# A change to a kernel

A Trainium2 kernel in Tile. Each change is traced through the code before it is run; then its result is given, and at the end why.

## The inputs

From the reference program:

~~~python
D_MODEL = 1024
BATCH = 1
SEQ = 512
DEPTH = 2
GRID_W = 64
CTX_LEN = 256
HEAD_DIM = 64
ROPE_THETA = 10000.0
EPS = 1e-6
Q_BLOCK = 128
A_Q_HEADS = 8
A_KV_HEADS = 2
A_WIDTH = A_Q_HEADS * HEAD_DIM
A_KV_WIDTH = A_KV_HEADS * HEAD_DIM
B_WIDTH = D_MODEL // 2
B_WINDOWS = (2, 4, 8, 16)
B_GROUPS = len(B_WINDOWS)
B_GROUP_W = B_WIDTH // B_GROUPS
EVEN_IN = A_WIDTH + 2 * A_KV_WIDTH + B_WIDTH
EVEN_MIX = A_WIDTH + B_WIDTH
C_Q_HEADS = 16
C_KV_HEADS = 4
C_WIDTH = C_Q_HEADS * HEAD_DIM
C_KV_WIDTH = C_KV_HEADS * HEAD_DIM
ODD_IN = C_WIDTH + 2 * C_KV_WIDTH
WINDOW = 128
N_SIDE = WINDOW // Q_BLOCK
BAND_BLOCKS = 2 * N_SIDE + 1
BAND_LEN = BAND_BLOCKS * Q_BLOCK
FFN_HIDDEN = int(math.ceil(8 * D_MODEL / 3 / 256)) * 256
N_EVEN = (DEPTH + 1) // 2
N_ODD = DEPTH // 2
NORM_EPS = 1e-6
A_HEADS = 8
A_NOPE = 64
A_ROPE = 32
A_KV_RANK = 128
A_V_DIM = 64
A_SCALE = (A_NOPE + A_ROPE) ** -0.5
IDX_HEADS = 8
IDX_DIM = 64
TOPK_MAX = 256
B_HEADS = 4
B_QK_DIM = 64
C_HEADS = 16
def setup_inputs(seed=0):
    out = dict(first_inputs(seed))
    for name, value in second_inputs(seed + 1).items():
        if name != "x":
            out[name + "_2"] = value
    return out
def setup_inputs(seed=0):
    import zlib
    import numpy as np
    out = dict(_drawn_inputs(seed))
    spreads = {}
    factors = {'g_pre_mix': 2.685,
     'we_q_gain': 8.0,
     'we_k_gain': 8.0,
     'wo_sink': 64.0,
     'norm_mix_2': 6.447,
     'norm_ffn_2': 6.014,
     'norm_final_2': 8.096,
     'ev_kv_gain_2': 8.0,
     'ev_lambda_2': 7.579,
     'ev_subln_2': 8.0,
     'od_cmp_pe_2': 4.639}
    for name, (base, spread) in spreads.items():
        noise = np.random.default_rng([zlib.crc32(name.encode()), seed]).standard_normal(out[name].shape)
        drawn = base * np.exp(spread * noise) if base else spread * noise
        out[name] = __import__('jax').numpy.asarray(drawn.astype(out[name].dtype))
    for name, factor in factors.items():
        out[name] = (out[name] * factor).astype(out[name].dtype)
    return out
~~~

## The kernel

This version passes the check below. Parts that the changes do not touch are left out, as marked.

~~~python
import math
import numpy as np
import concourse.bass as bass
import concourse.tile as tile
from concourse import mybir
F32 = mybir.dt.float32
F32R = mybir.dt.float32r
BF16 = mybir.dt.bfloat16
I32 = mybir.dt.int32
AF = mybir.ActivationFunctionType
OP = mybir.AluOpType
AX = mybir.AxisListType
D = 1024
KT = 8
NF = 22
FPARTS = ((0, 8), (8, 16), (16, 22))
QPARTS = ((0, 4), (4, 8), (8, 12), (12, 16), (16, 22))
NEG = -1.0e30
EPS = 1e-6
def _rope_tables(pos, dim):
    inv = np.float32(10000.0) ** (-np.arange(0, dim, 2, dtype=np.float32) / np.float32(dim))
    ang = pos.astype(np.float32)[:, None] * inv[None, :].astype(np.float32)
    return np.cos(ang).astype(np.float32), np.sin(ang).astype(np.float32)
def _tok(t):
    return np.ascontiguousarray(t.reshape(4, 128, -1).transpose(1, 0, 2))
# ... lines 26 to 48 left out
        sel[w::32, w, :] = 1.0
    c["sel"] = sel
    pm = np.zeros((128, 4, 896), np.float32)
    s = np.arange(512)
    for g, w in enumerate((2, 4, 8, 16)):
        lo_ = np.clip(s - w // 2, 0, 512)
        hi_ = np.clip(s + w - w // 2, 0, 512)
        m = ((s[:, None] >= lo_[None, :]) & (s[:, None] < hi_[None, :])).astype(np.float64)
        m = m / (hi_ - lo_)[None, :] - np.eye(512)
        pm[:, g, 0:256] = m[0:128, 0:256]
        pm[:, g, 256:640] = m[128:256, 0:384]
        pm[:, g, 640:896] = m[384:512, 256:512]
    c["pool_m"] = pm
    valid = (31 + 16 * np.arange(32)[None, :] <= pos[:, None]) & (np.arange(32)[None, :] < 31)
    cm = np.where(valid, np.float32(0), np.float32(NEG))
    c["cmp_mask"] = _tok(cm)
    c["cmp_valid"] = _tok((pos >= 31).astype(np.float32)[:, None])
    return c
def _chunk(w, cols, ktr=4):
    w = w[:, cols] if not isinstance(cols, slice) else w[:, cols]
    n = w.shape[1]
    k = w.shape[0] // 128 // ktr
    return np.ascontiguousarray(w.reshape(k, ktr, 128, n).transpose(0, 2, 1, 3)).reshape(k, 128, ktr * n)
def _r(a, n):
    return np.arange(a, a + n)
def _cols(v):
    return np.ascontiguousarray(v.reshape(-1, 128).T)
def _ffn_layout(gate, up, down):
    g = gate.reshape(8, 128, NF, 128)
    u = up.reshape(8, 128, NF, 128)
    wi = np.stack([g, u], 3).transpose(2, 1, 0, 3, 4)
    wi = np.ascontiguousarray(wi).reshape(NF, 128, 2048)
    d = down.reshape(NF, 128, 2, 512).transpose(2, 1, 0, 3)
    return wi, np.ascontiguousarray(d)
def layout(i):
    o = dict(constants())
    o["x"] = i["x"][0]
    o["ctx"] = i["ctx"][0]
    o["c"] = np.stack([_cols(i["c"][0]), _cols(i["c_ctx"])], 2)
    o["w_mod"] = i["w_mod"]
    w = i["w_mod"][0, :, :2048].reshape(8, 128, 2, 8, 128)
    o["w_mod0"] = np.ascontiguousarray(w.transpose(3, 1, 0, 2, 4)).reshape(8, 128, 2048)
    o["b_mod0"] = np.stack([_cols(i["b_mod"][0, 1024 * v:1024 * v + 1024]) for v in range(2)], 1)
    b = np.zeros((2, 3, 128, 512), np.float32)
    gp = np.zeros((2, 2, 128, 512), np.float32)
    for l in range(2):
        for q in range(3):
            for j in range(4):
                b[l, q, 32 * j:32 * j + 2] = i["b_mod"][l, (4 * q + j) * 512:(4 * q + j + 1) * 512]
        for j in range(2):
            gp[l, 0, 32 * j:32 * j + 2] = i["g_post_mix"][l, j * 512:(j + 1) * 512]
            gp[l, 1, 64 + 32 * j:64 + 32 * j + 2] = i["g_post_ffn"][l, j * 512:(j + 1) * 512]
    o["b_mod"], o["g_post"] = b, gp
    o["g_pre"] = np.stack([_cols(i["g_pre_mix"][l]) for l in range(2)]
                          + [_cols(i["g_pre_ffn"][l]) for l in range(2)], 1)
    w = i["we_in"][0]
    for g in range(2):
        o[f"l0_in{g}"] = _chunk(w, np.concatenate([_r(256 * g, 256), _r(512 + 64 * g, 64), _r(640 + 64 * g, 64)]))
    o["l0_in2"] = _chunk(w, _r(768, 512))
    o["qk_gain"] = np.concatenate([np.tile(i["we_q_gain"][0], 4), i["we_k_gain"][0]])[None, :]
    o["we_pool"] = np.ascontiguousarray(i["we_pool"][0].transpose(1, 0, 2))
    o["we_pool_scale"] = _cols(i["we_pool_scale"][0])
    wo = i["we_out"][0]
    for h in range(2):
        o[f"l0_out{h}"] = _chunk(wo, _r(512 * h, 512))
    w = i["wo_in"][0]
    o["l1_kv"] = _chunk(w, _r(1024, 512))
    for g in range(4):
        o[f"l1_in{g}"] = _chunk(w, np.concatenate([_r(256 * g, 256), _r(1024 + 64 * g, 64), _r(1280 + 64 * g, 64)]))
    wo = i["wo_out"][0]
    for h in range(2):
        o[f"l1_out{h}"] = _chunk(wo, _r(512 * h, 512))
    o["sink"] = i["wo_sink"]
    for l in range(2):
        o[f"f{l}_in"], o[f"f{l}_out"] = _ffn_layout(i["w_ffn_in"][l][:, :2816], i["w_ffn_in"][l][:, 2816:],
                                                    i["w_ffn_out"][l])
    o["g_norm"] = np.stack([i["norm_mix_2"][0], i["norm_ffn_2"][0], i["norm_mix_2"][1], i["norm_ffn_2"][1]])
    o["g_final"] = i["norm_final_2"][None, :]
    w = i["ev_w_in_2"][0]
    o["l2_in0"] = _chunk(w, _r(928, 512))
    o["l2_in1"] = _chunk(w, np.concatenate([_r(1440, 64), _r(896, 32), _r(768, 128), _r(1504, 8)]))
    for g in range(2):
        o[f"l2_q{g}"] = _chunk(w, np.concatenate([_r(256 * g, 256), _r(512 + 128 * g, 128)]))
    for h in range(4):
        o[f"l2_d{h}"] = _chunk(w, np.concatenate([_r(1512 + 128 * h, 128), _r(2024 + 128 * h, 128),
                                                  _r(2536 + 128 * h, 128)]))
    o["kv_gain"] = i["ev_kv_gain_2"]
    uk = i["ev_w_uk_2"][0].transpose(1, 0, 2)
    o["w_uk"] = np.concatenate([uk, uk], 0)
    o["w_uv"] = np.ascontiguousarray(i["ev_w_uv_2"][0].transpose(1, 0, 2))
    o["lam"] = i["ev_lambda_2"][0].reshape(1, 256)
    o["subln"] = i["ev_subln_2"]
    for h in range(2):
        o[f"l2_out{h}"] = _chunk(i["ev_w_out_2"][0], _r(512 * h, 512))
    w = i["od_w_in_2"][0]
    o["l3_kc"] = _chunk(w, np.concatenate([_r(1024, 256), _r(2560, 48)]))
    o["l3_vc"] = _chunk(w, _r(1280, 256))
    for g in range(4):
        o[f"l3_in{g}"] = _chunk(w, np.concatenate([_r(256 * g, 256)] + [_r(b0 + 64 * g, 64)
                                                                       for b0 in (1536, 2048, 1792, 2304)]))
    wo = i["od_w_out_2"][0]
    for h in range(2):
        o[f"l3_out{h}"] = _chunk(wo, _r(512 * h, 512))
    o["cmp_pe"] = np.ascontiguousarray(i["od_cmp_pe_2"][0].reshape(2, 16, 128).transpose(2, 0, 1))
    o["cmp_w1"] = np.ascontiguousarray(i["od_cmp_w1_2"][0].reshape(2, 16, 128, 128).transpose(0, 2, 1, 3))
    w2 = i["od_cmp_w2_2"][0]
    o["cmp_w2"] = np.stack([w2[0], w2[0], w2[1]], 1)
    for l in range(2):
        o[f"f{2 + l}_in"], o[f"f{2 + l}_out"] = _ffn_layout(i["ffn_w_gate_2"][l], i["ffn_w_up_2"][l],
                                                            i["ffn_w_down_2"][l])
    return {k: np.ascontiguousarray(v) for k, v in o.items()}
class Halves:
    def __init__(self, tiles):
        self.tiles = tiles
    def __getitem__(self, at):
        p, k, tok = at
        if isinstance(k, slice):
            i = k.start // 4
            return self.tiles[i][p, k.start - 4 * i:k.stop - 4 * i, tok]
        return self.tiles[k // 4][p, k % 4, tok]
def emit(tc, a, out, layers=(0, 1, 2, 3), dbg=None):
    nc = tc.nc
    P = 128
    V, S, G, T = nc.vector, nc.scalar, nc.gpsimd, nc.tensor
    opened = []
    def open_pool(name, side=None):
        kw = {} if side is None else {"side": side}
        m = tc.tile_pool(name=name, bufs=1, reuse_waits="tile", **kw)
        p = m.__enter__()
        opened.append(m)
        return m, p
    def close(m):
        opened.remove(m)
        m.__exit__(None, None, None)
    mps = tc.tile_pool(name="psum", bufs=1, space=bass.MemoryType.PSUM)
    ps = mps.__enter__()
    opened.append(mps)
    _, cst = open_pool("cst")
    _, wp = open_pool("wp")
    _, sm = open_pool("sm")
    _, hp = open_pool("hp")
    turn = {"mm": 0, "s": 0, "pt": 0, "pv": 0}
    spare = ["mm"]
    banks = {"mm": 1, "s": 3, "pt": 2, "pv": 1}
    def bank(tag):
        k = tag
        if spare[0] == tag:
            turn[tag] += 1
            if turn[tag] % (banks[tag] + 1) == 0:
                k = "x"
        return ps.tile([P, 512], F32, tag=k, name=tag, bufs=banks.get(k, 1))
    def mm_tile():
        return bank("mm")
    def s_tile():
        return bank("s")
    def pt_tile():
        return bank("pt")
    def pv_tile():
        return bank("pv")
    def raw_tile():
        return wp.tile([P, 2048], F32, tag="raw", name="raw", bufs=2)
    def big():
        return wp.tile([P, D], F32, tag="big", name="big", bufs=2)
    def scratch(n):
        return wp.tile([P, D], BF16, tag="scr", name="scr", bufs=1)[:, :n]
    attn = [None]
    def t2():
        return wp.tile([P, 512], F32, tag="t2", name="t2", bufs=3)
    def col(n=1, tag="c", bufs=6, dt=F32):
        return sm.tile([P, 8], dt, tag=tag, name=tag, bufs=bufs)[:, :n]
    narrow = col
    def ts(tt, w=128):
        return slice(tt * w, tt * w + w)
    ident = cst.tile([P, P], F32, name="ident")
    nc.sync.dma_start(ident, a["ident"])
    identb = cst.tile([P, P], BF16, name="identb")
    V.tensor_copy(identb, ident)
    maskb = cst.tile([P, 2, P], BF16, name="maskb")
    UP, LO = maskb[:, 0, :], maskb[:, 1, :]
    mf = t2()
    nc.sync.dma_start(mf[:, :256], a["masks"].rearrange("p a b -> p (a b)"))
    V.tensor_copy(maskb, mf[:, :256].rearrange("p (a b) -> p a b", a=2))
    def copy(dst, src, scale=None):
        S.activation(dst, src, AF.Copy, **({} if scale is None else {"scale": scale}))
    def sub(dst, x, y):
        V.tensor_tensor(dst, x, y, OP.subtract)
    def split(hi, lo, src):
        copy(hi, src)
        sub(lo, src, hi)
    def rstd(ss, n, mult=1.0, eps=EPS):
        w = ss.shape[-1]
        def col(w, tag, bufs=6):
            if w <= 8:
                return narrow(w, tag, bufs)
            return sm.tile([P, 16], F32, tag=tag + "w", name=tag, bufs=1 + (tag == "nz"))[:, :w]
        v, z, t = col(w, "nv"), col(w, "nz", 8), col(w, "nt")
        f = 8192.0 ** 2 / mult ** 2
        V.tensor_scalar(v, ss, f / n, eps * f, op0=OP.mult, op1=OP.add)
        V.tensor_scalar(z.bitcast(I32), v.bitcast(I32), -0.5, 0x5F3759DF - 2 ** 31, op0=OP.mult, op1=OP.add)
        for c in (-3.0, -12.0, -768.0):
            if w == 1:
                V.scalar_tensor_tensor(t, v, z, z, op0=OP.mult, op1=OP.mult)
            else:
                V.tensor_tensor(t, z, z, OP.mult)
                V.tensor_tensor(t, t, v, OP.mult)
            z2 = col(w, "nz", 8)
            V.scalar_tensor_tensor(z2, t, c, z, op0=OP.add, op1=OP.mult)
            z = z2
        return z
    def unit(src, k, c, p=None, bufs=4):
        n = k * c
        p = wp if p is None else p
        hi = p.tile([P, 1024], F32R, tag="wh", name="wh", bufs=bufs)[:, :n].rearrange("p (k c) -> p k c", k=k)
        lo = p.tile([P, 1024], F32R, tag="wl", name="wl", bufs=bufs)[:, :n].rearrange("p (k c) -> p k c", k=k)
        split(hi, lo, src)
        return hi, lo
    def chunk(name, ncols, p=None):
        r = []
        for i in range(2):
            raw = raw_tile()
            nc.sync.dma_start(raw[:, :4 * ncols], a[name][i])
            v = raw[:, :4 * ncols].rearrange("p (k c) -> p k c", k=4)
            n = 4 if ncols <= 256 else 2
            for u in range(0, 4, n):
                hi, lo = unit(v[:, u:u + n, :], n, ncols, p)
                r += [(hi[:, k, :], lo[:, k, :]) for k in range(n)]
        return r
    def mm3(o, x, w, start, stop):
        T.matmul(o, x[0], w[0], start=start, stop=False)
        T.matmul(o, x[0], w[1], start=False, stop=False)
        T.matmul(o, x[1], w[0], start=False, stop=stop)
    def gemm_tok(o, h, tok, w):
        n = len(w)
        for kt in range(n):
            mm3(o, (h[0][:, kt, tok], h[1][:, kt, tok]), w[kt], kt == 0, kt == n - 1)
    def issue(mms, first=True, last=True):
        for k, (o, l, r) in enumerate(mms):
            T.matmul(o, l, r, start=first and k == 0, stop=last and k == len(mms) - 1, skip_group_check=True)
    def square_sum(x, n):
        ss = col()
        S.activation(scratch(n), x, AF.Square, accum_out=ss)
        return ss
    def to_h(xn, h, tok, evac):
        for half in range(2):
            pt = pt_tile()
            for j in range(4):
                T.transpose(pt[:, ts(j)], xn[:, ts(4 * half + j)], ident)
            evac(pt, slice(4 * half, 4 * half + 4))
    def prenorm(xt, h, tok, grow):
        r = rstd(square_sum(xt, D), D)
        xn = big()
        V.scalar_tensor_tensor(xn, xt, r, grow, op0=OP.mult, op1=OP.mult)
        def evac(pt, k):
            split(h[0][:, k, tok], h[1][:, k, tok], pt.rearrange("p (a b) -> p a b", a=4))
        to_h(xn, h, tok, evac)
    def prenorm_mod(xt, h, tok, gcol, scol):
        r = rstd(square_sum(xt, D), D)
        xn = big()
        V.tensor_scalar(xn, xt, r, None, op0=OP.mult)
        def evac(pt, k):
            ht = t2().rearrange("p (a b) -> p a b", a=4)
            for j in range(4):
                kk = k.start + j
                S.activation(ht[:, j, :], pt[:, ts(j)], AF.Identity, scale=gcol[:, kk:kk + 1],
                             bias=scol[:, kk:kk + 1])
            V.tensor_copy(h[0][:, k, tok], ht)
            sub(h[1][:, k, tok], ht, h[0][:, k, tok])
        to_h(xn, h, tok, evac)
    def g_row(name, k, p):
        g = p.tile([P, D], F32, tag="grow", name="grow", bufs=1)
        nc.sync.dma_start(g, a[name][k:k + 1].to_broadcast([P, D]))
        return g
    def new_h(p=None, n=512):
        p = hp if p is None else p
        return tuple(p.tile([P, KT, n], F32R, tag=f"h{x}", name=f"h{x}") for x in "hl")
    def out_last(l, hid, f0, fp, put, after, row, spare_unit=None):
        nk = len(hid)
        ws = []
        for half in range(2):
            w = []
            for k0 in range(0, nk, 4):
                m = min(4, nk - k0)
                raw = raw_tile()
                nc.sync.dma_start(raw[:, :m * 512], a[f"f{l}_out"][half, :, f0 + k0:f0 + k0 + m, :]
                                  .rearrange("p k c -> p (k c)"))
                v = raw[:, :m * 512].rearrange("p (k c) -> p k c", k=m)
                for u in range(0, m, 2):
                    if spare_unit and half and k0 + u:
                        p = spare_unit()
                        split(*p, v[:, u:u + 2, :])
                        w += [(p[0][:, k, :], p[1][:, k, :]) for k in range(2)]
                    elif half and k0 + u == nk - 2:
                        for j in range(2):
                            p = tuple(row(x) for x in "hl")
                            split(*p, v[:, u + j, :])
                            w.append(p)
                    else:
                        hi, lo = unit(v[:, u:u + 2, :], 2, 512, *((fp, 1) if half and k0 + u else ()))
                        w += [(hi[:, k, :], lo[:, k, :]) for k in range(2)]
            ws.append(w)
        for tt in range(4):
            for half in range(2):
                o = (mm_tile, s_tile)[half]()
                for k, w in enumerate(ws[half]):
                    mm3(o, (hid[k][0][:, ts(tt)], hid[k][1][:, ts(tt)]), w, k == 0, k == nk - 1)
                put(tt, half, o)
                if half == 1 and tt > 0:
                    after(tt - 1)
        after(3)
    def hidden(l, f, h, n, fp, dst):
        raw = raw_tile()
        nc.sync.dma_start(raw, a[f"f{l}_in"][f])
        v = raw.rearrange("p (k w c) -> p k w c", k=8, w=2)
        pg, pu = s_tile(), (pv_tile if n == 512 and f == 1 else s_tile)()
        ws = [unit(v[:, :, w, :], 8, 128) for w in range(2)]
        for tok in ((slice(0, 256), slice(256, 512)) if n == 512 and f < 2 else (slice(0, n),)):
            for o, (hi, lo) in ((pg, ws[0]), (pu, ws[1])):
                for kt in range(8):
                    T.matmul(o[:, tok], hi[:, kt, :], h[0][:, kt, tok], start=kt == 0, stop=False,
                             skip_group_check=True)
                    T.matmul(o[:, tok], hi[:, kt, :], h[1][:, kt, tok], start=False, stop=False,
                             skip_group_check=True)
                    T.matmul(o[:, tok], lo[:, kt, :], h[0][:, kt, tok], start=False, stop=kt == 7,
                             skip_group_check=True)
        S.activation(dst, pg[:, :n], AF.Tanh, scale=0.5)
        V.scalar_tensor_tensor(dst, dst, 1.0, pg[:, :n], op0=OP.add, op1=OP.mult)
        V.scalar_tensor_tensor(dst, dst, 0.5, pu[:, :n], op0=OP.mult, op1=OP.mult)
    def ffn(l, h, ntt, fp, put, pump=lambda: None, after=None):
        n = ntt * 128
        for part, (f0, f1) in enumerate(FPARTS):
            hid = []
            for f in range(f0, f1):
                t = fp.tile([P, n], F32, tag="t", name="t", bufs=3)
                hidden(l, f, h, n, fp, t)
                hh, hl = (fp.tile([P, n], F32R, tag=f"h{x}", name=f"h{x}", bufs=8) for x in "hl")
                split(hh, hl, t)
                hid.append((hh, hl))
                pump()
            nk = f1 - f0
            if part == len(FPARTS) - 1 and ntt == 4:
                out_last(l, hid, f0, fp, lambda tt, half, o: put(tt, half, part, o), after,
                         lambda x: fp.tile([P, 512], F32R, tag=f"h{x}", name=f"h{x}", bufs=8))
                return
            for half in range(2):
                acc = [mm_tile() if tt % 2 == 0 else s_tile() for tt in range(ntt)]
                units = []
                for k0 in range(0, nk, 4):
                    m = min(4, nk - k0)
                    raw = raw_tile()
                    nc.sync.dma_start(raw[:, :m * 512], a[f"f{l}_out"][half, :, f0 + k0:f0 + k0 + m, :]
                                      .rearrange("p k c -> p (k c)"))
                    v = raw[:, :m * 512].rearrange("p (k c) -> p k c", k=m)
                    units += [(k0 + u, min(2, m - u), v[:, u:min(u + 2, m), :]) for u in range(0, m, 2)]
                late = []
                for ui, (k0, m, src) in enumerate(units):
                    hi, lo = unit(src, m, 512)
                    steps = [(k0 + k, (hi[:, k, :], lo[:, k, :])) for k in range(m)]
                    if ui >= len(units) - 3:
                        late += steps
                        continue
                    for tt in range(ntt):
                        for k, w in steps:
                            mm3(acc[tt], (hid[k][0][:, ts(tt)], hid[k][1][:, ts(tt)]), w, k == 0, False)
                for tt in range(ntt):
                    for k, w in late:
                        mm3(acc[tt], (hid[k][0][:, ts(tt)], hid[k][1][:, ts(tt)]), w, k == 0, k == nk - 1)
                    put(tt, half, part, acc[tt])
                pump()
    def ffn7(l, h, fp, add, put, after, pump=lambda: None):
        def load(half, par, q0, tag, t=None):
            new = t is None
            if new:
                t = fp.tile([P, 2, 512], F32, tag=tag, name=tag, bufs=1 + (tag == "tw"))
            src = a[f"f{l}_out"][half, :, 2 * q0 + par:2 * q0 + par + 3:2, :]
            if new:
                nc.sync.dma_start(t, src)
            else:
                G.dma_start(t, src, accum_op=OP.add)
            return t
        for part, (f0, f1) in enumerate(QPARTS[:-1]):
            nq = (f1 - f0) // 2
            q0 = f0 // 2
            b11, b21, b22 = (load(h_, p_, q0, f"b{p_ + 1}{h_ + 1}") for h_, p_ in ((0, 0), (0, 1), (1, 1)))
            tw = load(0, 0, q0, "tw")
            load(1, 0, q0, "tw", tw)
            t3 = load(1, 0, q0, "tw")
            load(1, 1, q0, "tw", t3)
            def weights(src):
                return unit(src, nq, 512)
            hs = []
            for q in range(nq):
                tp = fp.tile([P, 2, 512], F32, tag="tp", name="tp", bufs=1)
                a11, a12, a21, a22 = tp[:, 0, :256], tp[:, 1, :256], tp[:, 0, 256:], tp[:, 1, 256:]
                s4 = fp.tile([P, 3, 256], F32, tag="s4", name="s4", bufs=1)
                hq = [fp.tile([P, 7, 256], F32R, tag=f"h{x}", name=f"h{x}", bufs=2) for x in "hl"]
                hs.append(hq)
                def parts(k, src):
                    split(hq[0][:, k, :], hq[1][:, k, :], src)
                hidden(l, f0 + 2 * q, h, 512, fp, tp[:, 0, :])
                pump()
                parts(0, a11)
                s3 = t2()[:, :256]
                sub(s3, a11, a21)
                parts(6, s3)
                if q == nq - 1:
                    ws = [weights(b11), weights(tw)]
                    load(1, 1, q0, "tw", tw)
# ... lines 456 to 462 left out
            X, Y, Z = [pt_tile(), pt_tile()], [mm_tile(), mm_tile()], [s_tile(), s_tile()]
            def run(acc, blk, w, qs, start):
                for i in range(2):
                    for q in qs:
                        x = [hs[q][c][:, blk, ts(i)] for c in range(2)]
                        for n, (c, u) in enumerate(((0, w[0]), (0, w[1]), (1, w[0]))):
                            T.matmul(acc[i], x[c], u[:, q, :], start=start and q == 0 and n == 0,
                                     stop=q == nq - 1 and n == 2, skip_group_check=True)
            seen = set()
            def out(acc, tt, half, sign):
                for i in range(2):
                    add(tt + i, half, part == 0 and (tt, half) not in seen, sign, acc[i])
                seen.add((tt, half))
# ... lines 476 to 498 left out
        for f in range(f0, f1):
            t = fp.tile([P, 2, 512], F32, tag="tp", name="t", bufs=1)[:, 0, :]
# ... lines 501 to 503 left out
            if j == 0:
                pool = [fp.tile([P, 3, 512], F32R, tag=f"h{x}", name=f"h{x}", bufs=2) for x in "hl"]
            hid.append(tuple(p[:, j, :] for p in pool))
            split(*hid[-1], t)
        def spare_unit():
            return tuple(fp.tile([P, 2, 512], F32R, tag=t, name="wo", bufs=n) for t, n in next(homes))
        out_last(l, hid, f0, fp, put, after, None, spare_unit)
    TILES = [(tt, half) for tt in range(4) for half in range(2)]
    def out_proj(names, otf, steps, op, put, both=True):
        w, last, o2 = {}, None, {}
        def parts(step):
# ... lines 515 to 519 left out
            o2[tt] = tuple(op.tile([P, KT, P], F32R, tag=f"o{x}", name="o", bufs=2) for x in "hl")
# ... lines 521 to 541 left out
    def rope(dst, src, nh, hd, tab, sub2=1, pool=False):
        b = attn[0].tile([P, 512], F32, tag="rb", name="rb", bufs=1)[:, :nh * hd]
        q = hd // (2 * sub2)
        def v3(t):
            return t.rearrange("p (h d) -> p h d", h=nh)
        def v5(t):
            return t.rearrange("p (h s r q) -> p h s r q", h=nh, s=sub2, r=2)
# ... lines 549 to 554 left out
    def dup(x, n):
        d = (big() if attn[0] is None else attn[0].tile([P, 512], F32, tag="dup", name="dup", bufs=2))[:, :128 * n]
        G.tensor_scalar(d.rearrange("p (n a w) -> p n a w", n=n, a=2),
                        x.rearrange("p (n w) -> p n w", n=n)[:, :, None, :].to_broadcast([P, n, 2, 64]),
                        1.0, None, op0=OP.mult)
        return d
    def q_stacks(pt, qs, nq, tok, scale=0.125):
        v = pt.rearrange("p (j t) -> p j t", t=P)[:, 0:nq // 2, :]
        for b in range(2):
            q, o = slice(64 * b, 64 * b + 64), slice(64 - 64 * b, 128 - 64 * b)
            copy(qs[q, b::2, tok], v[q], scale)
            V.scalar_tensor_tensor(qs[o, b::2, tok], v[q], scale, qs[q, b::2, tok], op0=OP.mult, op1=OP.subtract)
    def qk_stacks(r, nk, qs, ks, kl, tok):
        pt = pt_tile()
        for j in range(2):
            T.transpose(pt[:, ts(j)], r[:, ts(j)], ident)
        kk = dup(r[:, 256:256 + 64 * nk], nk)
        for j in range(nk):
            T.transpose(pt[:, ts(2 + j)], kk[:, ts(j)], ident)
        q_stacks(pt, qs, 4, tok)
        v = pt.rearrange("p (j t) -> p j t", t=P)[:, 2:2 + nk, :]
        split(ks[:, :, tok], kl[:, :, tok], v)
    def runs(bl):
        i = 0
        while i < len(bl):
            j = i + 1
            while j < len(bl) and bl[j][0] is bl[i][0] and bl[j][2] == bl[j - 1][2] + 128:
                j += 1
            yield i, j
            i = j
# ... lines 585 to 604 left out
    def softmax(banks, pp, pmax, pbufs, sink=None, gate=None, norm=True):
# ... lines 606 to 613 left out
        p = pp.tile([P, 128 * pmax], F32, tag="p", name="p", bufs=pbufs)
# ... lines 615 to 637 left out
    def softmax2(o, pp, pbufs, gate=None, norm=True):
        n = o.shape[-1]
        m, d, r = col(2, "m"), col(2, "d"), col(2, "r")
        V.tensor_reduce(m, o, AX.X, OP.max, negate=True)
        p = pp.tile([P, 512], F32, tag="p", name="p", bufs=pbufs)
# ... lines 643 to 653 left out
    def transpose_p(p, nblk, dst):
        for b0 in range(0, nblk, 4):
            n = min(4, nblk - b0)
            pt = pt_tile()
            for j in range(n):
                T.transpose(pt[:, ts(j)], p[:, ts(b0 + j)], ident)
            copy(dst[:, b0:b0 + n, :], pt[:, :n * 128].rearrange("p (b q) -> p b q", b=n))
    def pair_mm(pv, v, pt, first, last):
        for b in range(2):
            T.matmul(pv[64 * b:64 * b + 64, :], v, pt[:, b, :], start=first, stop=last, skip_group_check=True)
    def group_attn(qs, q0, branches, pp, nbmax, dst, pre=None, pbufs=4, ptbufs=3):
        pv = pv_tile()[:, :256]
        for pair in range(2):
# ... lines 667 to 671 left out
            if callable(branches):
                pt = pp.tile([P, nbmax, 2, P], F32, tag="pt", name="pt", bufs=ptbufs)
# ... lines 674 to 680 left out
            for bi, br in enumerate(branches):
                nblk = len(br["blocks"])
                pt = pp.tile([P, nbmax, 2, P], F32, tag="pt", name="pt", bufs=ptbufs)[:, :nblk]
# ... lines 684 to 693 left out
    def rope_table(p, name, hd):
        t = p.tile([P, 2, 4, hd], F32, name=name)
        nc.sync.dma_start(t, a[name])
        return t
    def causal(ks, kl, v, qt, diag=UP):
        return [(ks, kl, 128 * kt, diag if kt == qt else None, v(kt)) for kt in range(qt + 1)]
    def layer3(x, h):
        m3, p3 = open_pool("l3")
        otf = p3.tile([P, KT, 512], F32, name="otf")
        m3b, p3 = open_pool("l3b")
        gates = p3.tile([P, 4, 48], F32, name="gates")
        tab = rope_table(p3, "rope64", 64)
        kc = p3.tile([P, 4, 2, 32], F32R, name="kc")
        vc = p3.tile([32, 4, 64], F32, name="vc")
        cmask = p3.tile([P, 4, 32], BF16, name="cmask")
        cvalid = p3.tile([P, 4, 1], F32, name="cvalid")
# ... lines 710 to 712 left out
        small = pg.tile([P, 512], F32, tag="p", name="small", bufs=4)
# ... lines 714 to 719 left out
        pe32 = pg.tile([P, 4, 2, P], F32, tag="pt", name="pe32", bufs=3)
# ... lines 721 to 724 left out
        def rows(kv):
            n = (304, 256)[kv]
            tp = pg.tile([P, 4, 512], F32, tag="qs", name="tp", bufs=2)
# ... lines 728 to 748 left out
        def hidden(kv):
# ... lines 750 to 771 left out
            y = pg.tile([P, 4, 2, P], F32, tag="pt", name="y", bufs=3)
# ... lines 773 to 777 left out
        def compressed(kv):
            o = s_tile()
            if kv == 0:
                T.matmul(o[:, :128], w2[:, 0:2, :].rearrange("p a d -> p (a d)"), ys[0].rearrange("p g n -> p (g n)"), start=True, stop=True)
                split(kc[:, :, 0, :], kc[:, :, 1, :], o[:, :128].rearrange("p (g n) -> p g n", g=4))
            else:
                for g in range(4):
                    T.matmul(o[0:32, 64 * g:64 * g + 64], ys[1][:, g, :], w2[:, 2, :], start=True, stop=True)
                copy(vc, o[0:32, 0:256].rearrange("p (g d) -> p g d", g=4))
        def project(g):
            qs = pg.tile([P, 4, 512], F32R, tag="qs", name="qs", bufs=2)
            ks = pg.tile([P, 2, 512], F32R, tag="ks", name="ks", bufs=2)
            kl = pg.tile([P, 2, 512], F32R, tag="kl", name="kl", bufs=2)
            vt = pg.tile([P, 4, 2, 64], F32, tag="vt", name="vt", bufs=2)
# ... lines 792 to 814 left out
        def both(hh, qs, ks, kl, vt, qt, gate):
            n = 128 * qt + 128
            o = s_tile()[:, :2 * n].rearrange("p (b k) -> p b k", b=2)
            q = qs[:, hh, ts(qt)]
            issue([(o, q, ks[:, :, :n]), (o, q, kl[:, :, :n]),
                   (o[:, :, ts(qt)], identb, UP[:, None, :].to_broadcast([P, 2, P]))])
            p, _, _ = softmax2(o, pg, 4, gate[:, 3 * hh + 1:3 * hh + 3])
            return p, [vt[:, kt, b, :] for b in range(2) for kt in range(qt + 1)]
        for g in range(4):
# ... lines 824 to 827 left out
            for qt in range(4):
# ... lines 829 to 851 left out
                pch = pg.tile([32, 4, P], F32, tag="pc", name="pc", bufs=2)
# ... lines 853 to 865 left out
    A_SCALE = 96 ** -0.5
    def layer2(x, h):
        m2, p2 = open_pool("l2")
        otfb = p2.tile([P, 4, 512], F32, name="otfb")
        def otfa(dt, p=p2):
            return p.tile([P, 4, 512], dt, tag="otfa", name="otfa", bufs=1)
# ... lines 872 to 874 left out
        selm = p2.tile([P, 3, 512], BF16, name="selm")
        accs = [p2.tile([P, 128 * qt + 128], F32, name=f"acc{qt}") for qt in range(1, 4)]
        iw = p2.tile([P, 4, 8], F32, name="iw")
        krs = p2.tile([96, 512], F32R, name="krs")
        vk = p2.tile([P, 4, P], F32, name="vk")
        kvg = p2.tile([P, P], F32, name="kvg")
        sln = p2.tile([P, P], F32, name="sln")
        lam, nlam, sc, c0, sc2 = (p2.tile([P, 1], F32, name=f"lam{k}") for k in range(5))
        ck = p2.tile([P, 2, 512], F32R, name="ck")
# ... lines 884 to 897 left out
        V.tensor_scalar(sc, sc, 1.0, None, op0=OP.max)
# ... lines 899 to 903 left out
        iq = pd.tile([P, 4, 512], F32R, tag="k", name="iq", bufs=2)
        iqs = [iq[:, 0:2, :], iq[:, 2:4, :]] + [pd.tile([P, 2, 512], F32R, tag=t, name="iqs", bufs=2) for t in ("qs", "pt")]
        ik = pd.tile([P, 2, 512], F32R, tag="pt", name="ik", bufs=2)
        iks, ikl = ik[:, 0, :], ik[:, 1, :]
        def project(hd):
            qs = pd.tile([P, 2, 512], F32R, tag="qs", name="qs", bufs=2)
            k = pd.tile([P, 4, 512], F32R, tag="k", name="k", bufs=2)
            ks, kl = k[:, 0:2, :], k[:, 2:4, :]
            vt = pd.tile([P, 4, P], F32, tag="vt", name="vt", bufs=2)
# ... lines 913 to 939 left out
        for f0, hd, tb in ((0, 64, tab), (64, 32, tab32)):
            q = hd // 2
            b = attn[0].tile([P, 512], F32, tag="rb", name="rb", bufs=1)[:, :4 * hd].rearrange("p (t c) -> p t c", t=4)
# ... lines 943 to 979 left out
        for qt in range(1, 4):
            n = 128 * qt + 128
            acc = accs[qt - 1][:, :n]
            for hh in range(8):
                (o, _, _), = scores(iqs[hh // 2], hh % 2, 128 * qt, causal(iks, ikl, lambda kt: None, qt, None))
                r = pd.tile([P, 512], F32, tag="p", name="p", bufs=5)[:, :n]
# ... lines 986 to 993 left out
        def top():
            for qt in range(1, 4):
                n = 128 * qt + 128
                acc = accs[qt - 1][:, :n]
                for k in range(16):
                    m8 = col(8, "m4")
                    tc.keep_in_program_order(V.max(m8, acc))
                    tc.keep_in_program_order(V.match_replace(acc, m8, acc, -3.0e38))
                    if k == 15:
                        V.tensor_scalar(selm[:, qt - 1, :n], acc, -2.0e38, NEG, op0=OP.is_gt, op1=OP.mult)
                    yield
        topk = top()
        def finish(hd, ys, ss):
            ss2, rr = col(4, "ss", 16), col(4, "ss", 16)
            V.tensor_scalar(ss2, ss, sc2, None, op0=OP.mult)
            V.tensor_scalar(rr, rstd(ss2, 128, mult=1.0 - (0.8 - 0.6 * math.exp(0.0))), sc, None, op0=OP.mult)
            for qt in range(4):
                V.scalar_tensor_tensor(ys[:, ts(qt)], ys[:, ts(qt)], rr[:, qt:qt + 1], sln, op0=OP.mult, op1=OP.mult)
            pt = pt_tile()
            for qt in range(4):
                T.transpose(pt[:, ts(qt)], ys[:, ts(qt)], ident)
            copy(otfb[:, hd, :], pt)
        qn, qr = {}, {}
        def project_q(g):
# ... lines 1018 to 1020 left out
            else:
                qn[1] = [pd.tile([P, 2, 512], F32R, tag="qs", name="qn", bufs=2) for _ in range(2)]
            qr[g] = pd.tile([P, 4, 512], F32R, tag="k", name="qr", bufs=2)[0:96]
# ... lines 1024 to 1054 left out
        for hd in range(4):
# ... lines 1056 to 1061 left out
            ys = pd.tile([P, 512], F32, tag="ys", name="ys", bufs=2)
            ss = col(4, "ss", 16)
            for qt in range(4):
# ... lines 1065 to 1083 left out
                pt = pd.tile([P, 4, 2, P], F32, tag="pt", name="pt", bufs=2)[:, :, 0, :]
# ... lines 1085 to 1113 left out
        for q2 in range(2):
            for g in range(2):
                ol = [pd.tile([P, 2, 512], F32R, tag="qs", name="ol", bufs=2).rearrange("p a (b c) -> p (a b) c", b=2)
                      for c in "hl"]
                for qt in (2 * q2, 2 * q2 + 1):
                    n = 128 * qt + 128
                    pv = pv_tile()
                    for pair in range(2):
                        pt = pd.tile([P, 4, 2, P], F32, tag="pt", name="pt", bufs=2)[:, :qt + 1]
# ... lines 1123 to 1157 left out
    def add_half(x):
        def put(tt, half, o):
            V.tensor_tensor(x[tt][:, ts(half, 512)], x[tt][:, ts(half, 512)], o, OP.add)
        return put
    def finish2(l, x, m, otf, after):
        mo, po = open_pool("op")
        add = add_half(x)
        h = new_h()
        gr = g_row("g_norm", 2 * l - 3, po)
        def put(tt, half, o):
            add(tt, half, o)
            return (lambda: prenorm(x[tt], h, ts(tt), gr)) if half else None
# ... lines 1170 to 1173 left out
        def add7(tt, half, first, sign, o):
            d = x[tt][:, ts(half, 512)]
            V.tensor_tensor(d, d, o, OP.add if sign > 0 else OP.subtract)
        ffn7(l, h, fp, add7, add, after(x, fp))
        close(mf)
    def load_mods():
        cs = md.tile([P, KT, 32], F32, name="cs")
# ... lines 1181 to 1185 left out
        V.tensor_scalar(t, t, 0.5, 0.5, op0=OP.mult, op1=OP.add)
        V.tensor_tensor(cs[:, :, 0:2], t, c, OP.mult)
        gpre = md.tile([P, 4, KT], F32, name="gpre")
        nc.sync.dma_start(gpre, a["g_pre"])
        modc = [md.tile([P, 6, KT, 2], F32, name=f"modc{l}") for l in range(2)]
        gcols = [md.tile([P, 2, 2, KT], F32, name=f"gcol{l}") for l in range(2)]
        return cs, gpre, modc, gcols
    def mod_quad(l, q, acc, hold=8, pace=1, slot=raw_tile):
        cs, gpre, modc, gcols = mods
        row = t2() if q == 0 else md.tile([P, 512], F32, tag="row", name="row", bufs=2)
# ... lines 1196 to 1221 left out
    def gate_rows(l, k, who, p, bufs=2):
# ... lines 1223 to 1228 left out
        gg = p.tile([P, D], F32, tag="gg", name="gg", bufs=bufs)
# ... lines 1230 to 1235 left out
    def mod_cols(l, k, who):
        return mods[3][l][:, k, who, :], mods[2][l][:, 3 * k, :, who]
    def post_half(y, o, ss, gg, half, add=0):
        d = y[:, ts(half, 512)]
        if add:
            V.tensor_tensor(d, d, o, OP.add if add > 0 else OP.subtract)
            o = d
        S.activation(scratch(512), o, AF.Square, accum_out=ss[half])
        V.tensor_tensor(d, o, gg[:, ts(half, 512)], OP.mult)
    def post(x, y, ss, xin=None):
        s2 = col()
        V.tensor_tensor(s2, ss[0], ss[1], OP.add)
        V.scalar_tensor_tensor(x, y, rstd(s2, D), x if xin is None else xin, op0=OP.mult, op1=OP.add)
    def ffn_block1(l, h, x, fp, who, pump=lambda: None, after=None):
        y, gg = [], []
        ss = [[col(1, "ss", 16) for _ in range(2)] for _ in x]
        def put(tt, half, part, o):
            if not y:
                y.extend(fp.tile([P, D], F32, tag="y", name="y", bufs=len(x)) for _ in x)
# ... lines 1255 to 1266 left out
        def add7(tt, half, first, sign, o):
            if not y:
                y.extend(fp.tile([P, D], F32, tag="y", name="y", bufs=len(x)) for _ in x)
                gg.append(gate_rows(l, 1, who, fp, 1))
            d = y[tt][:, ts(half, 512)]
            if first:
                copy(d, o, None if sign > 0 else -1.0)
            else:
                V.tensor_tensor(d, d, o, OP.add if sign > 0 else OP.subtract)
        ffn7(l, h, fp, add7, lambda tt, half, o: put(tt, half, 2, o), after, pump)
    def layer0(after):
        h = new_h()
        m0, p0 = open_pool("l0")
        otfa = p0.tile([P, 4, 768], F32, name="otfa")
        mh, ph = open_pool("l0h")
        hc = new_h(ph, 256)
        qkg = ph.tile([P, 320], F32, name="qkg")
        psc = ph.tile([P, 4], F32, name="psc")
        tab = ph.tile([P, 2, 4, 64], F32, name="tab")
        mx, px = open_pool("l0x")
        xT = px.tile([P, KT, 768], F32, name="xT")
        raws = [px.tile([P, 1536], F32, name=f"raw{i}") for i in range(2)]
        bcol = px.tile([P, 2, KT], F32, name="bcol")
        cs, gpre, modc, gcols = mods
        HH = ((h, 0, 512), (hc, 512, 256))
        def load_x(tt):
            xt = big() if tt < 2 else px.tile([P, D], F32, name=f"xin{tt}")
            nc.sync.dma_start(xt, a["x"][ts(tt)] if tt < 4 else a["ctx"][ts(tt - 4)])
            return xt
        def norm_x(tt, xt, r):
            V.tensor_scalar(xt, xt, r, None, op0=OP.mult)
            for half in range(2):
                pt = pt_tile()
                for j in range(4):
                    T.transpose(pt[:, ts(j)], xt[:, ts(4 * half + j)], ident)
                (copy if half else V.tensor_copy)(xT[:, 4 * half:4 * half + 4, ts(tt)], pt.rearrange("p (a b) -> p a b", a=4))
        def load_mod(kt):
            raw = raw_tile() if kt % 3 else px.tile([P, 2048], F32, tag="mr", name="mr", bufs=1)
            nc.sync.dma_start(raw, a["w_mod0"][kt])
            return raw.rearrange("p (k c) -> p k c", k=8)
# ... lines 1307 to 1322 left out
        def operands(kt):
            for who, (hh, t0, n) in enumerate(HH):
                t = xT[:, kt, t0:t0 + n]
                V.tensor_scalar(t, t, gcols[0][:, 0, who, kt:kt + 1], modc[0][:, 0, kt, who:who + 1], op0=OP.mult,
                                op1=OP.add)
                split(hh[0][:, kt, :], hh[1][:, kt, :], t)
        def group():
            qs = pa.tile([P, 4, 768], F32R, tag="qs", name="qs", bufs=2)
            ks = pa.tile([P, 1, 768], F32R, tag="ks", name="ks", bufs=2)
            kl = pa.tile([P, 1, 768], F32R, tag="kl", name="kl", bufs=2)
            vt = pa.tile([P, 6, 64], F32, tag="vt", name="vt", bufs=2)
            return qs, ks, kl, vt
        def head_sums(o, ss):
            sq = big()[:, :320]
            S.activation(sq, o[:, :320], AF.Square)
            V.tensor_reduce(ss, sq.rearrange("p (h d) -> p h d", h=5), AX.X, OP.add)
        def heads(tt, r, ops):
            qs, ks, kl, vt = ops
            if tt < 4:
                r2 = t2()[:, :320]
                rope(r2, r, 5, 64, tab[:, :, tt, :], 2)
                r = r2
            qk_stacks(r, 1, qs, ks, kl, ts(tt))
        def head_norm(v, n):
            sq = big()[:, :n * 320].rearrange("p (h d) -> p h d", d=64)
            S.activation(sq, v, AF.Square)
            ss = col(5, "m4") if n == 1 else sm.tile([P, 16], F32, tag="ssw", name="ssw", bufs=1)[:, :5 * n]
            V.tensor_reduce(ss, sq, AX.X, OP.add)
            rs = rstd(ss, 64)
            V.tensor_tensor(v, v, rs[:, :, None].to_broadcast([P, 5 * n, 64]), OP.mult)
            v = v.rearrange("p (t h) d -> p t (h d)", t=n)
            G.tensor_tensor(v, v, qkg[:, None, :].to_broadcast([P, n, 320]), OP.mult)
        def project1():
# ... lines 1356 to 1358 left out
            for tt in range(6):
# ... lines 1360 to 1362 left out
                r = pa.tile([P, 320], F32, tag="pj", name="pj", bufs=2)
# ... lines 1364 to 1367 left out
        def project_u():
            t = pa.tile([P, 4, 768], F32R, tag="qs", name="u", bufs=2).bitcast(F32)
            u.append(t.rearrange("p a b -> p (a b)").rearrange("p (t c) -> p t c", t=6))
            w = chunk("l0_in2", 512)
            for tt in range(6):
                o = mm_tile()
                gemm_tok(o, h if tt < 4 else hc, ts(tt % 4), w)
                copy(u[0][:, tt, :], o)
                yield
# ... lines 1377 to 1379 left out
        def load_w(i):
            nc.sync.dma_start(raws[i], a["l0_in0"][i])
            v = raws[i].rearrange("p (k c) -> p k c", k=4)
            for n in range(2):
                hi, lo = unit(v[:, 2 * n:2 * n + 2, :], 2, 384)
                w0.extend((hi[:, k, :], lo[:, k, :]) for k in range(2))
# ... lines 1386 to 1414 left out
        for t0 in (0, 3):
            r = pa.tile([P, 6, 2, P], F32, tag="pt", name="pj", bufs=2).rearrange("p a b c -> p (a b c)")[:, :960]
# ... lines 1417 to 1447 left out
        for g in range(4):
            pm = pa.tile([P, 6, 2, P], F32, tag="pt", name="pm", bufs=2).rearrange("p a b c -> p (a b c)")[:, :896]
            nc.sync.dma_start(pm, a["pool_m"][:, g, :])
            for f0, n, plan in ((0, 512, ((0, 0, 0, 256), (1, 256, 0, 384), (2, 256, 128, 384), (3, 640, 256, 256))),
# ... lines 1452 to 1454 left out
                dh, dl = (pa.tile([P, 1, 768], F32R, tag=x, name="d", bufs=2)[:, 0, :n] for x in ("ks", "kl"))
# ... lines 1456 to 1468 left out
        def put(tt, half, o):
            xt = (x + xc)[tt]
            if half == 0:
                ss[tt] = [col(1, "ss", 16) for _ in range(2)]
            post_half(xt, o, ss[tt], gg[tt // 4], half)
            def then():
                xin = big()
                nc.sync.dma_start(xin, a["x"][ts(tt)] if tt < 4 else a["ctx"][ts(tt - 4)])
                post(xt, xt, ss[tt], xin)
                prenorm_mod(xt, h if tt < 4 else hc, ts(tt % 4), *mod_cols(0, 1, tt // 4))
            return then if half else None
# ... lines 1480 to 1486 left out
        first = mod_quad(1, 0, pv_tile, slot=lambda p=fp: p.tile([P, 2048], F32, tag="mr", name="mr", bufs=2))
        turns = [0]
        def pump():
            turns[0] += 1
            if more and turns[0] % 2:
                next(first, None)
# ... lines 1493 to 1501 left out
        def pump2():
            turns2[0] += 1
            if more and turns2[0] == 2:
                step()
            elif turns2[0] > 2:
                next(steps, None)
# ... lines 1508 to 1510 left out
    def context(xc, mxc, p):
        hc = [Halves([p.tile([P, 4, 256], F32R, tag="y", name="hc", bufs=4) for _ in range(2)]) for _ in range(2)]
# ... lines 1513 to 1516 left out
        kcs, kcl = (pk.tile([P, 4, 256], F32R, name=f"kc{c}") for c in "sl")
        vcx = pk.tile([P, 2, 4, 64], F32, name="vcx")
# ... lines 1519 to 1532 left out
    def layer1(x, ctx, h, after):
        mk, kcs, kcl, vcx = ctx
        m1, p1 = open_pool("l1")
        otf = p1.tile([P, KT, 512], F32, name="otf")
        m1b, p1 = open_pool("l1b")
        tab = rope_table(p1, "rope_ax", 64)
        sk = p1.tile([P, 2, 16], F32, name="sk")
# ... lines 1540 to 1544 left out
        def project(g):
            qs = pg.tile([P, 4, 512], F32R, tag="qs", name="qs", bufs=2)
            ks = pg.tile([P, 1, 512], F32R, tag="ks", name="ks", bufs=2)
            kl = pg.tile([P, 1, 512], F32R, tag="kl", name="kl", bufs=2)
            vt = pg.tile([P, 4, 64], F32, tag="vt", name="vt", bufs=2)
# ... lines 1550 to 1575 left out
                def sink(hh, g=g):
                    k = 4 * g + hh
                    return sk[:, 0, k:k + 1], sk[:, 1, k:k + 1]
# ... lines 1579 to 1588 left out
        y = [po.tile([P, D], F32, tag="y", name="y", bufs=2) for tt in range(4)]
        ss = {}
        h = new_h()
        def put(tt, half, o):
            if half == 0:
                ss[tt] = [col(1, "ss", 16) for _ in range(2)]
            post_half(y[tt], o, ss[tt], gg, half)
            def then():
                post(x[tt], y[tt], ss[tt])
                prenorm_mod(x[tt], h, ts(tt), *mod_cols(1, 1, 0))
            return then if half else None
# ... lines 1600 to 1603 left out
        ffn_block1(1, h, x, fp, 0, after=after(x, fp))
        close(mf)
    def open_x():
        _, xp = open_pool("xp", "right")
        x = [xp.tile([P, D], F32, name=f"x{tt}") for tt in range(4)]
        if layers[0] > 1:
            return x, None, None
        mxc, xp = open_pool("xc", "right")
        return x, [xp.tile([P, D], F32, name=f"xc{tt}") for tt in range(2)], mxc
# ... lines 1613 to 1622 left out
                def final(tt):
                    r = rstd(square_sum(x[tt], D), D)
                    V.scalar_tensor_tensor(x[tt], x[tt], r, gf, op0=OP.mult, op1=OP.mult)
                    nc.sync.dma_start(out[ts(tt)], x[tt])
# ... lines 1627 to 1630 left out
            def norm(tt):
                if tt == 0:
                    ready[l] = new_h()
                if l == 1:
                    prenorm_mod(x[tt], ready[l], ts(tt), *mod_cols(1, 0, 0))
                else:
                    prenorm(x[tt], ready[l], ts(tt), gr)
# ... lines 1638 to 1672 left out
def kernel(**inputs):
    import concourse.bacc as bacc
    from concourse.bass_utils import run_bass_kernel_spmd
    arrays = layout({k: np.asarray(v) for k, v in inputs.items()})
    nc = bacc.Bacc("TRN2", target_bir_lowering=False, num_devices=1)
    aps = {n: nc.dram_tensor(f"in_{n}_dram", v.shape, mybir.dt.from_np(v.dtype), kind="ExternalInput").ap()
           for n, v in arrays.items()}
    out = nc.dram_tensor("out_0_dram", (512, D), F32, kind="ExternalOutput").ap()
    with tile.TileContext(nc, schedule_with_timeline_sim=True) as tc:
        emit(tc, aps, out)
    r = run_bass_kernel_spmd(nc, [{f"in_{n}_dram": v for n, v in arrays.items()}], core_ids=[0])
    return r.results[0]["out_0_dram"].reshape(1, 512, D)
~~~

## The check

Each version is built for the chip and then run in the instruction-level simulator with its race detector on. The run must end, and the outputs must be finite and agree with the reference within bounds. A version can fail by a data race, a semaphore race, a deadlock, NaN or inf, wrong values, a read of memory that it has not written, or a refusal by the build. The simulator fills memory that was never written with NaN and refuses most reads of bytes that still belong to an earlier tile. Tile gives a tile its slot at its first write; tiles of one tag take their slots in the order in which the code first writes them, while other ready work may be reordered; a deadlock over slots is found when the kernel is built. The race detector takes semaphore waits and drains, with what follows from them, as order. Queue order serves between TensorE's matmuls and transposes, except in the row-tile case below; on another engine it does not order a compute instruction's write after an earlier compute instruction's read, whatever the distance. It also counts as data races, when nothing orders them, two engines on one PSUM bank and 32-partition quadrant, reads included; two matmuls from different row tiles of one tiling mode into one bank and quadrant; and two Pool instructions in which different Q7 cores both read or both write the same 16 partitions, the cores being counted from each operand's start partition. A wait on an engine's compute instruction covers its earlier compute instructions. Most reads of SBUF or PSUM bytes last written under another tensor's name are refused, padding included.

## Change 1, to the kernel above

~~~diff
--- before.py
+++ after.py
@@ -246,13 +246,14 @@
         V.tensor_scalar(v, ss, f / n, eps * f, op0=OP.mult, op1=OP.add)
         V.tensor_scalar(z.bitcast(I32), v.bitcast(I32), -0.5, 0x5F3759DF - 2 ** 31, op0=OP.mult, op1=OP.add)
         for c in (-3.0, -12.0, -768.0):
+            z2 = col(w, "nz", 8)
             if w == 1:
-                V.scalar_tensor_tensor(t, v, z, z, op0=OP.mult, op1=OP.mult)
+                G.tensor_scalar(t, v, z, z, op0=OP.mult, op1=OP.mult)
+                G.tensor_scalar(z2, t, c, z, op0=OP.add, op1=OP.mult)
             else:
                 V.tensor_tensor(t, z, z, OP.mult)
                 V.tensor_tensor(t, t, v, OP.mult)
-            z2 = col(w, "nz", 8)
-            V.scalar_tensor_tensor(z2, t, c, z, op0=OP.add, op1=OP.mult)
+                V.scalar_tensor_tensor(z2, t, c, z, op0=OP.add, op1=OP.mult)
             z = z2
         return z
     def unit(src, k, c, p=None, bufs=4):
~~~

### Trace

1. The diff has one hunk, in `rstd`.
   - `z2 = col(w, "nz", 8)` moves to the top of the loop body and serves both branches.
   - For `w == 1`, `V.scalar_tensor_tensor(t, v, z, z, ...)` becomes `G.tensor_scalar(t, v, z, z, ...)`. The z2 update becomes `G.tensor_scalar(z2, t, c, z, op0=OP.add, op1=OP.mult)`.
   - For wider w, the z2 line is only indented into the else branch.
   - Tags touched are nv, nz and nt in pool `sm`, with [P, 8] F32 tiles sliced to [:, :1]. No PSUM bank, DMA or hand-written semaphore is touched.

2. Arithmetic of the first replaced op. The old form was (v op0 z) op1 z, with z as scalar and then as tensor: (v*z)*z. The new form is (v op0 s1) op1 s2 with both scalars z: (v*z)*z. With one column per partition, a per-partition scalar and a [P,1] tensor name the same element. The operand order and rounding points match.

3. Second op. Old: `V.scalar_tensor_tensor(z2, t, c, z, op0=OP.add, op1=OP.mult)` is (t+c)*z. New: s1 = c, s2 = z, giving (t+c)*z. Trips:
   - c = -3.0 takes the seed z and yields z2a.
   - c = -12.0 takes z2a and yields z2b.
   - c = -768.0 takes z2b and yields z2c, which is returned.

   The `z = z2` line remains outside the if, so each trip feeds the next. The seed may be negative because of `- 2 ** 31`, and the same signs pass through the same products.

4. Are the operands legal on Pool? The Trainium skill's GPSIMD page bars PSUM and nothing else here. v, z, t and z2 all come from `sm`, an SBUF pool. All are F32, so the two pointer scalars share a dtype. The I32 bitcasts stay on V. `dup` already issues `G.tensor_scalar`, though with an immediate and None. The skill does not state the Pool form with a pointer scalar, alone or mixed with an immediate. That leaves a small open risk of H, with no printed line against the form.

5. Does the moved `col` call change slots? A slot is given at first write. In a w = 1 call the nz first writes are the seed (V), then z2a, z2b and z2c (Pool), in the same order as before. That is 4 of 8 slots per call, so the seed of the third call reuses slot 0. The nt tag takes one slot per call, written by Pool on each trip. nv takes one slot, written by V and read by Pool. For wide w, nzw has bufs 2: seed 0, z2a 1, z2b 0, z2c 1. Trip 2's write to slot 0 follows the last seed read, because `V.tensor_tensor(t, z, z, ...)` and the z2a op precede it. First-write order there is also unchanged.

6. Is Pool reading V's results ordered? v and the seed are written by `V.tensor_scalar` and read by the first Pool op. These are accesses to tracked tiles on two engines, so the framework puts a wait on the Pool op. The consumer of z2c, for example `V.scalar_tensor_tensor(xn, xt, r, grow, ...)`, is a read after a Pool write and gets its wait likewise.

7. Pool to Pool. The skill's GPSIMD page warns that consecutive Pool instructions are no barrier between Q7 cores. Op 2 reads the t written by op 1, and trip 2's op 1 reads z2a. All operands start at partition 0 and span 128, so core k touches only partitions 16k to 16k+15 in each. The RAW pairs are tracked dependencies on tiles and receive waits.

   Can trip 2's write of t overtake trip 1's read of t? Trip 1's reader is the op that writes z2a, and trip 2's t write reads z2a. The wait on z2a's completion therefore also closes the write-after-read.

8. Slot reuse across engines. V's seed in the third call overwrites a seed slot last read by Pool in the first call. The slot's release depends on all accessors, Pool's included, so the V write waits for them. The same holds for nv. For nt, writer and readers are all Pool in w = 1 calls, and the release again covers them.

9. Can Pool's queue form a cycle? Pool also carries `dup`, the `head_norm` multiply and the accumulating `G.dma_start` in `load`. That DMA waits for the first load and its slot, and its accumulate source is a DRAM input. Later Pool arithmetic may stand behind it.

   The tw slot is released by `weights(tw)`, whose splits use S and V and need raw data but no later `rstd` result. In `out_last`, `after(tt - 1)` follows the final part, when no `load` remains to issue. Parts of `ffn7` are left out, as are `layer0`'s steps, but the chain seen runs one way. Eight nz slots hold two whole calls.

10. Weighing. The values are identical, the slot order is unchanged, and the two chained Pool ops have matching core shares. The riskiest new access is trip 2's write of t against trip 1's Pool read. It is closed by `G.tensor_scalar(z2, t, c, z, ...)`, whose output the next t op must wait for. The residue is the Pool's acceptance of an immediate mixed with a pointer scalar. The forecast is that the version passes.

Verdict before the run: it passes the check (chance of passing: 88 in 100).

### Result

The version passed the check.

## Why change 1 passed

A near version was refused by the build:

~~~text
ValueError: I-3543: Engine Pool is invalid for TensorScalarPtr instruction. Must be DVE. A scalar_tensor_tensor runs only on the Vector engine (DVE), and the compiler refuses the program. Use nc.vector.scalar_tensor_tensor
  line 538, in out_proj: then()
  line 1478, in then: post(xt, xt, ss[tt], xin)
  line 1249, in post: V.scalar_tensor_tensor(x, y, rstd(s2, D), x if xin is None else xin, op0=OP.mult, op1=OP.add)
  line 251, in rstd: G.scalar_tensor_tensor(t, v, z, z, op0=OP.mult, op1=OP.mult)
~~~

From that version to this one:

~~~diff
--- before.py
+++ after.py
@@ -249,6 +249,6 @@
             z2 = col(w, "nz", 8)
             if w == 1:
-                G.scalar_tensor_tensor(t, v, z, z, op0=OP.mult, op1=OP.mult)
-                G.scalar_tensor_tensor(z2, t, c, z, op0=OP.add, op1=OP.mult)
+                G.tensor_scalar(t, v, z, z, op0=OP.mult, op1=OP.mult)
+                G.tensor_scalar(z2, t, c, z, op0=OP.add, op1=OP.mult)
             else:
                 V.tensor_tensor(t, z, z, OP.mult)
~~~

The easiest place to break was the choice of Pool instruction. In the near version the `w == 1` branch held `G.scalar_tensor_tensor(t, v, z, z, ...)`, and the build refused it: "A scalar_tensor_tensor runs only on the Vector engine (DVE)". That rule comes from the message. The passing lines call `G.tensor_scalar` instead, with `z` as a scalar operand where it had been the tensor operand.

The swap keeps the values because the branch is guarded by `if w == 1:`. Each operand is one column, so `z` as a per-partition scalar is the same element, and both forms give `(v*z)*z` and `(t+c)*z`.

The tiles come from `sm`, an SBUF pool, so the GPSIMD page's ban on Pool access to PSUM is not met. The same page warns that one Pool instruction does not fence the Q7 cores for the next. Here `t`, `v`, `z` and `z2` are all sliced from `[P, 8]` tiles starting at partition 0, so each core reads back only its own partitions. Tile tracks the dependencies between `V` and `G` and adds the waits.

The w > 1 branch keeps its instructions on `V`. Moving `z2 = col(w, "nz", 8)` up changes no slot order, since a slot is given at first write.

A run on a chip: not run.

The trace in hindsight. Step 4 came closest to the deciding point: it asked whether Pool accepts the `tensor_scalar` form with pointer scalars and left a small risk open. The result settles it for the builder and simulator: both a pair of pointer scalars and an immediate mixed with one are accepted. Steps 2 and 3 showed the values unchanged, and step 7 closed the order between the Pool instructions.



Step 9 rested partly on left-out lines of `ffn7` and `layer0`; the pass shows that Tile found no slot deadlock in this build. The trace did not ask whether `scalar_tensor_tensor` itself could have been issued on Pool, which is what the near version tested.

To carry over. When an instruction moves from the Vector engine to Pool, check that the builder allows that instruction there; `scalar_tensor_tensor` is refused, and `tensor_scalar` replaces it only where the tensor operand is one column per partition, as under `w == 1`.
